# A change to a kernel

A Trainium2 kernel in raw Bass. Each change is traced through the code before it is run; then its result is given, and at the end why.

## The inputs

From the reference program:

~~~python
D_MODEL = 2048
BATCH = 1
SEQ = 256
DEPTH = 2
GRID_W = 64
CTX_LEN = 256
N_MIXERS = 2
N_SSD = (DEPTH + 1) // 2
N_MLA = DEPTH // 2
SSD_EXPAND = 2
D_INNER = SSD_EXPAND * D_MODEL
SSD_HEAD_DIM = 64
SSD_HEADS = D_INNER // SSD_HEAD_DIM
SSD_GROUPS = 8
SSD_STATE = 128
SSD_CONV = 5
SSD_CHUNK = 128
SSD_GN = SSD_GROUPS * SSD_STATE
CONV_CH = D_INNER + 2 * SSD_GN
SSD_IN = 2 * D_INNER + 2 * SSD_GN + 2 * SSD_HEADS
DT_MIN = 1e-3
DT_MAX = 1e-1
MLA_HEADS = 16
Q_RANK = 512
KV_RANK = 512
QK_NOPE = 128
QK_ROPE = 64
V_DIM = 128
MLA_GATE = MLA_HEADS * V_DIM
MLA_IN = Q_RANK + KV_RANK + QK_ROPE + MLA_GATE
ATTN_BLOCK = 128
ROPE_BASE = 10000.0
ALPHA = (2 * DEPTH) ** 0.25
BETA = (8 * DEPTH) ** -0.25
LN_EPS = 1e-5
RMS_EPS = 1e-6
kernel_name = 'hybrid_ssd_mla_deepnorm_prefix'
_drawn_inputs = setup_inputs
def setup_inputs(seed: int = 0) -> dict:
    key = jax.random.key(seed)
    ks = iter(jax.random.split(key, 40))
    def nrm(shape, scale):
        return jax.random.normal(next(ks), shape, jnp.float32) * scale
    def unif(shape, lo, hi):
        return jax.random.uniform(next(ks), shape, jnp.float32, lo, hi)
    dt0 = jnp.exp(unif((N_SSD, 2, SSD_HEADS), math.log(DT_MIN), math.log(DT_MAX)))
    return {
        'x': nrm((BATCH, SEQ, D_MODEL), 1.0),
        'c': nrm((BATCH, D_MODEL), 1.0),
        'ctx': nrm((BATCH, CTX_LEN, D_MODEL), 1.0),
        'c_ctx': nrm((D_MODEL,), 1.0),
        'ada_w': nrm((DEPTH, D_MODEL, 3 * D_MODEL), D_MODEL ** -0.5),
        'ada_b': nrm((DEPTH, 3 * D_MODEL), 0.02),
        'ln_g': 1.0 + nrm((DEPTH, D_MODEL), 0.05),
        'ln_b': nrm((DEPTH, D_MODEL), 0.02),
        'ssd_w_in': nrm((N_SSD, D_MODEL, SSD_IN), D_MODEL ** -0.5),
        'ssd_conv_w': nrm((N_SSD, SSD_CONV, CONV_CH), SSD_CONV ** -0.5),
        'ssd_conv_b': nrm((N_SSD, CONV_CH), 0.02),
        'ssd_dt_bias': dt0 + jnp.log(-jnp.expm1(-dt0)),
        'ssd_a_log': jnp.log(unif((N_SSD, 2, SSD_HEADS), 1.0, 16.0)),
        'ssd_d': 1.0 + nrm((N_SSD, SSD_HEADS), 0.1),
        'ssd_norm_w': 1.0 + nrm((N_SSD, D_INNER), 0.05),
        'ssd_w_out': nrm((N_SSD, D_INNER, D_MODEL), BETA * D_INNER ** -0.5),
        'mla_w_in': nrm((N_MLA, D_MODEL, MLA_IN), D_MODEL ** -0.5),
        'mla_q_norm': 1.0 + nrm((N_MLA, Q_RANK), 0.05),
        'mla_kv_norm': 1.0 + nrm((N_MLA, KV_RANK), 0.05),
        'mla_w_uq': nrm((N_MLA, Q_RANK, MLA_HEADS * (QK_NOPE + QK_ROPE)), Q_RANK ** -0.5),
        'mla_w_ukv': nrm((N_MLA, KV_RANK, MLA_HEADS * (QK_NOPE + V_DIM)), KV_RANK ** -0.5),
        'mla_w_o': nrm((N_MLA, MLA_GATE, D_MODEL), BETA * MLA_GATE ** -0.5),
    }
def setup_inputs(seed=0):
    import zlib
    import numpy as np
    out = dict(_drawn_inputs(seed))
    spreads = {}
    factors = {'ctx': 3.468,
     'ada_b': 5.238,
     'ssd_conv_b': 8.0,
     'ssd_d': 8.0,
     'ssd_norm_w': 5.28,
     'mla_q_norm': 8.0,
     'mla_kv_norm': 8.0}
    for name, (base, spread) in spreads.items():
        noise = np.random.default_rng([zlib.crc32(name.encode()), seed]).standard_normal(out[name].shape)
        drawn = base * np.exp(spread * noise) if base else spread * noise
        out[name] = __import__('jax').numpy.asarray(drawn.astype(out[name].dtype))
    for name, factor in factors.items():
        out[name] = (out[name] * factor).astype(out[name].dtype)
    return out
~~~

## The kernel

This version passes the check below. Parts that the changes do not touch are left out, as marked.

~~~python
from contextlib import ExitStack
import numpy as np
import concourse.bass as bass
from concourse import mybir
F32 = mybir.dt.float32
F32R = mybir.dt.float32r
ALU = mybir.AluOpType
ACT = mybir.ActivationFunctionType
AX = mybir.AxisListType
P = 128
D = 2048
KT = D // P
T = 512
TC = 256
NC = T // P
GROUPS = 8
GT = 4
HG = 8
HD = 64
TAPS = 5
RING = 4
UNIT = 1024
RANK = 512
HEADS = 16
SCALE = (128 + 64) ** -0.5
ALPHA = 4 ** 0.25
LN_EPS = 1e-5
RMS_EPS = 1e-6
DT_UNITS = 2
PROJ_UNITS = 20
WOUT_AT = DT_UNITS + GROUPS * PROJ_UNITS
WOUT_UNITS = 16
MLA_AT = WOUT_AT + 4 * WOUT_UNITS
GATE_UNITS = 32
LATENT_UNITS = 18
HEAD_AT = MLA_AT + GATE_UNITS + LATENT_UNITS
HEAD_UNITS = 7
WO_AT = HEAD_AT + 4 * HEAD_UNITS
WO_UNITS = 8
UNITS = WO_AT + 4 * WO_UNITS
SPLIT_AHEAD = 3
# ... lines 42 to 45 left out
ADAL = 64
ADA_K = D // GROUPS
ADA_UNITS = 16
ADA_DOTS = 8
CONV_AT = 0
NORM_AT = CONV_AT + GROUPS * 36
ADA0_AT = NORM_AT + 32
ADAL_AT = ADA0_AT + 32
LNG_AT = ADAL_AT + 64
LNB_AT = LNG_AT + 16
QN_AT = LNB_AT + 16
KVN_AT = QN_AT + 4
COND_AT = KVN_AT + 4
PARS = COND_AT + 32
DT_ROW, WST_ROW, ECS_ROW, ETOT_ROW, A_ROW, D_ROW = 0, 8, 16, 24, 32, 40
TAB_ROWS = 41
LINKS_PER_GROUP = 60
STEPS = [(0, 0), (0, 1), (0, 2), (0, 3), (1, 1), (1, 0), (1, 3), (1, 2)]
DIAG = [0, 1, 3, 2]
READS_STATE = [n for n in range(8) if n not in (0, 4)]
MAKES_STATE = [n for n in range(8) if n not in (3, 7)]
SUM_BANK = [3, 6]
X_BANK = [6, 7, 4, 5]
class Step:
    def __init__(self, eng, sem):
        self.eng, self.sem, self.base, self.n = eng, sem, 0, 0
    def link(self, ins):
        self.n += 1
        ins.then_inc(self.sem, 1)
        self.eng.wait_ge(self.sem, self.base + self.n)
    def enter(self, i, start, per):
        self.base, self.n = i * per + start, 0
    def leave(self, turns, start, per):
        assert self.n == per, f"{self.n} links in a turn"
        self.base, self.n = start + turns * per, 0
def program(nc, hbm):
    with ExitStack() as ctx:
        def sem(name):
            return ctx.enter_context(nc.semaphore(name))
        place = [-(-nc.sbuf_base // 32) * 32]
        def sb(name, shape, dtype=F32):
            t = nc.alloc_sbuf_tensor_at(name, [P] + shape, dtype, offset=place[0])
            place[0] += int(np.prod(shape)) * 4
            place[0] = -(-place[0] // 32) * 32
            assert place[0] <= nc.sbuf_usable_end, (name, place[0])
            return t
# ... lines 92 to 108 left out
        region_l = place[0]
# ... lines 110 to 113 left out
        place[0] = region_l
        ada = sb("ada", [2, 4, ADA_K])
        condg = sb("condg", [2, ADA_K])
        part = sb("part", [ADAL, 2])
        sz = sb("sz", [NC, T])
        pad = sb("pad", [2, 2, TC + TAPS - 1])
        xbc = sb("xbc", [6, T])
        ccur = sb("ccur", [T])
        xtok = sb("xtok", [NC, T])
        y_t = xtok
        btok = sb("btok", [NC, P])
# ... lines 125 to 136 left out
        normg = sb("normg", [4])
        place[0] = region_u
        y_all = sb("y_all", [2 * KT, T])
        place[0] = region_l
        r_c = sb("r_c", [2, D])
        r_x = sb("r_x", [2, D])
        yr_hi = sb("yr_hi", [2, 2, T], F32R)
        yr_lo = sb("yr_lo", [2, 2, T], F32R)
        region_rows = place[0]
        gate0 = sb("gate0", [2, D])
        wtmp = sb("wtmp", [2, T])
        place[0] = region_rows
# ... lines 149 to 151 left out
        place[0] = region_l
        sq = sb("sq", [2, T])
        rsd = sb("rsd", [2, T])
        gate1 = sb("gate1", [D])
        place[0] = region_l + 2 * D * 4 * 2
        gates = sb("gates", [HEADS, TC])
        cq = sb("cq", [4, TC])
        ckv = sb("ckv", [4, T])
        cq_hi = sb("cq_hi", [4, TC], F32R)
        cq_lo = sb("cq_lo", [4, TC], F32R)
        ckv_hi = sb("ckv_hi", [4, T], F32R)
        ckv_lo = sb("ckv_lo", [4, T], F32R)
        kr = sb("kr", [T])
        trig = sb("trig", [2, TC])
        rot = sb("rot", [P])
        place[0] = region_u
# ... lines 168 to 177 left out
        place[0] = region_h
        rows1 = sb("rows1", [2, D])
        ps = ctx.enter_context(nc.psum_tensor("ps", [P, 8, T], F32))
# ... lines 181 to 186 left out
        hi_ready, lo_ready, w_used = sem("hi_ready"), sem("lo_ready"), sem("w_used")
        ada0_pe, ada0_dve, ada_used = sem("ada0_pe"), sem("ada0_dve"), sem("ada_used")
        condg_loaded, condg_ready, am_ready = sem("condg_loaded"), sem("condg_ready"), sem("am_ready")
# ... lines 190 to 197 left out
        pads_clear, tile_full, tile_evac, pad_ready = (
            sem("pads_clear"), sem("tile_full"), sem("tile_evac"), sem("pad_ready"))
        conv_done, silu_done = sem("conv_done"), sem("silu_done")
        xt_full, xtok_ready, bt_full, btok_ready = (
            sem("xt_full"), sem("xtok_ready"), sem("bt_full"), sem("btok_ready"))
        cb_full, cbs_ready, slice_ready = sem("cb_full"), sem("cbs_ready"), sem("slice_ready")
# ... lines 204 to 209 left out
            sem("gated"), sem("sq_done"), sem("var_ready"), sem("root_ready"), sem("y_normed"))
        ada_taken = sem("ada_taken")
        yt_full, yt_evac, y_spilled = sem("yt_full"), sem("yt_evac"), sem("y_spilled")
        y_loaded, res_loaded = sem("y_loaded"), sem("res_loaded")
        g0_full, g0_taken, g0_taken_act = sem("g0_full"), sem("g0_taken"), sem("g0_taken_act")
        yhi_ready, ylo_ready, wo_full, wo_taken = (
            sem("yhi_ready"), sem("ylo_ready"), sem("wo_full"), sem("wo_taken"))
# ... lines 217 to 239 left out
        block = ctx.enter_context(nc.Block())
        @block.sync
        def _(sp):
            def load_unit(s, slot, first=False):
                if not first:
                    sp.wait_ge(lo_ready, s - RING + 1)
                sp.dma_start(raw[:, slot, :], hbm["stream"][s]).then_inc(raw_loaded[slot], 16)
# ... lines 247 to 270 left out
            def load_ada(g, n):
                for u in (2 * n, 2 * n + 1):
                    if u >= 2:
                        sp.wait_ge(ada_used, g * ADA_UNITS * ADA_DOTS + (u - 1) * ADA_DOTS)
                    elif not isinstance(g, int) or g > 0:
                        sp.wait_ge(ada_used, g * ADA_UNITS * ADA_DOTS + (u - 1) * ADA_DOTS)
                    sp.dma_start(ada[:, u % 2], hbm["ada"][g * ADA_UNITS + u]).then_inc(ada_loaded[u % 2], 16)
            def load_group(g, proj):
                for j in range(PROJ_UNITS):
                    if proj:
                        load_unit(DT_UNITS + PROJ_UNITS * (g + 1) + j, (DT_UNITS + j) % RING)
                    if j == 6:
                        if not isinstance(g, int) or g > 0:
                            sp.wait_ge(ada_used, g * ADA_UNITS * ADA_DOTS)
                        sp.dma_start(condg[:], hbm["cond_groups"][g].to_broadcast([P, 2, ADA_K])).then_inc(
                            condg_loaded, 16)
                    if j % 2 == 0 and j >= 8:
                        load_ada(g, j // 2 - 4)
                load_ada(g, 6)
                load_ada(g, 7)
            load_group(0, True)
            with sp.Fori(1, GROUPS - 1) as i:
                load_group(i, True)
            for s in range(WOUT_AT, WOUT_AT + RING):
                load_unit(s, s % RING)
            load_group(GROUPS - 1, False)
            sp.wait_ge(w_used, WOUT_AT)
            for g in range(GROUPS):
                if g >= GROUPS - 1:
                    sp.wait_ge(y_spilled, 16 * GROUPS)
                elif g == 0:
                    sp.wait_ge(y_spilled, 16 * (GROUPS - 1))
                sp.dma_start(y_all[:, g * GT:g * GT + GT, :], hbm["y"][g]).then_inc(y_loaded, 16)
            sp.wait_ge(y_normed, GROUPS)
            sp.wait_ge(ada_taken, GROUPS)
            for n, rows in enumerate((r_c, r_x)):
                sp.dma_start(rows[:], hbm["x_tm"][2 * n:2 * n + 2].rearrange("c p n -> p c n")).then_inc(
                    res_loaded, 16)
            with sp.Fori(0, 2) as i:
                for b in range(2):
                    for u in range(WOUT_UNITS):
                        k = b * WOUT_UNITS + u + RING
                        load_unit(WOUT_AT + k + i * 2 * WOUT_UNITS, (WOUT_AT + k) % RING)
            sp.wait_ge(wo_taken, NC * 6)
            for n in range(2):
                sp.dma_start(rows0[:, n, :], hbm["ln_rows"][0, n].to_broadcast([P, D])).then_inc(rows0_loaded, 16)
            sp.dma_start(trig[:], hbm["trig"]).then_inc(trig_loaded, 16)
            sp.dma_start(rot[:], hbm["consts"][2]).then_inc(rot_loaded, 16)
            with sp.Fori(0, (UNITS - MLA_AT - RING) // RING - 1) as i:
                for q in range(RING):
# ... lines 321 to 331 left out
        def _(pool):
            def low(s, slot):
                pool.wait_ge(hi_ready, s + 1)
                nc.gpsimd.tensor_tensor(w_lo[:, slot], raw[:, slot], w_hi[:, slot].bitcast(F32),
                                        ALU.subtract).then_inc(lo_ready, 1)
            ahead = DT_UNITS + PROJ_UNITS + SPLIT_AHEAD
            for s in range(ahead):
                low(s, s % RING)
            def group(g, proj):
                for j in range(PROJ_UNITS):
                    if proj:
                        low(g * PROJ_UNITS + (ahead + j), (ahead + j) % RING)
                    h, odd = divmod(j, 2)
                    if odd and h < 8:
                        c = DIAG[h // 2]
                        pool.wait_ge(slice_ready, g + 1)
                        pool.wait_ge(seg_full, g * 8 + h)
                        for n, a in enumerate((a_hi, a_lo)):
                            for d in range(2):
                                heads = a[:, 2 * c + d, h % 2 * 4:h % 2 * 4 + 4].bitcast(F32)
                                ins = nc.gpsimd.tensor_tensor(
                                    am[:, n, d], tri[:, d].bitcast(F32).unsqueeze(1).to_broadcast([P, 4, P]),
                                    heads.unsqueeze(2).to_broadcast([P, 4, P]), ALU.mult)
                        ins.then_inc(am_ready, 1)
            pool.wait_ge(consts_ready, 1)
            group(0, True)
            with pool.Fori(1, GROUPS - 1) as i:
                group(i, True)
            group(GROUPS - 1, False)
            at = ahead + PROJ_UNITS * (GROUPS - 1)
            with pool.Fori(0, (UNITS - at) // RING) as i:
                for q in range(RING):
                    low(i * RING + (at + q), (at + q) % RING)
# ... lines 365 to 367 left out
        def _(act):
            step = Step(act, act_step)
            def split_high(s, slot, turn=None, first=False):
                act.wait_ge(raw_loaded[slot], 16 * turn)
                if not first:
                    act.wait_ge(w_used, s - RING + 1)
                nc.scalar.activation(w_hi[:, slot], raw[:, slot], ACT.Copy).then_inc(hi_ready, 1)
# ... lines 375 to 404 left out
            def silu_tiles(g):
                for t in range(6):
                    act.wait_ge(conv_done, 6 * g + t + 1)
                    nc.scalar.activation(xbc[:, t], xbc[:, t], ACT.Silu).then_inc(silu_done, 1)
            def silu_z(g):
                for c in range(NC):
                    act.wait_ge(w_used, DT_UNITS + PROJ_UNITS * (g + 1))
                    nc.scalar.activation(sz[:, c], ps[:, c], ACT.Silu).then_inc(tile_evac, 1)
# ... lines 413 to 420 left out
                    nc.scalar.activation(xw[:], xw[:], ACT.Exp).then_inc(cs_exp, 1)
            silu_tiles(0)
            silu_z(0)
            def group(g, proj):
                for j in range(PROJ_UNITS):
                    if proj:
                        s = DT_UNITS + PROJ_UNITS + j + SPLIT_AHEAD
                        act.wait_ge(raw_loaded[s % RING], 16 * (s // RING + 1) + g * 16 * (PROJ_UNITS // RING))
                        act.wait_ge(w_used, g * PROJ_UNITS + (s - RING + 1))
                        nc.scalar.activation(w_hi[:, s % RING], raw[:, s % RING], ACT.Copy).then_inc(hi_ready, 1)
                        if j % 2 == 0 and 2 <= j < 14:
                            evac_tile(g + 1, j // 2 - 1)
                    if j == 1:
                        for c in range(NC):
                            act.wait_ge(xt_full, NC * g + c + 1)
                            act.wait_ge(y_spilled, 16 * g)
                            act.wait_ge(gated, NC * g)
                            nc.scalar.activation(xtok[:, c], ps[:, X_BANK[c]], ACT.Copy).then_inc(xtok_ready, 1)
                    if j == 2:
                        act.wait_ge(bt_full, g + 1)
                        act.wait_ge(st_full, 6 * g)
                        nc.scalar.activation(btok[:].rearrange("p c n -> p (c n)"), ps[:, 6], ACT.Copy).then_inc(btok_ready, 1)
                    if j == 3:
                        act.wait_ge(condg_loaded, 16 * g + 16)
                        nc.scalar.activation(condg[:], condg[:], ACT.Silu).then_inc(condg_ready, 1)
                    if j % 2 == 0 and 2 <= j < 18:
                        h = j // 2 - 1
                        act.wait_ge(seg_full, 8 * g + h + 1)
                        act.wait_ge(yd_full, 8 * g + max(h - 1, 0))
                        nc.scalar.activation(em[:, h % 2].rearrange("p a n -> p (a n)"), ps[:, 4 + h % 2],
                                             ACT.Exp).then_inc(decay_ready, 1)
                    if j in (13, 15, 17, 19):
                        m = (j - 13) // 2
                        c = STEPS[4 + m][1]
                        act.wait_ge(gated, NC * g + m + 1)
                        nc.scalar.activation(sz[:, c], y[:, c], ACT.Square,
                                             accum_out=stat[:, c:c + 1]).then_inc(sq_done, 1)
                act.wait_ge(var_ready, g + 1)
                nc.scalar.activation(stat[:, 8:12], stat[:, 4:8], ACT.Sqrt).then_inc(root_ready, 1)
                if proj:
                    silu_tiles(g + 1)
                    silu_z(g + 1)
                for k in range(GT):
                    act.wait_ge(yt_full, GT * g + k + 1)
                    nc.scalar.activation(y_t[:, k], ps[:, 4 + k], ACT.Copy,
                                         scale=normg[:, k:k + 1]).then_inc(yt_evac, 1)
                act.wait_ge(yt_evac, GT * g + GT)
                act.dma_start(hbm["y"][g], y_t[:]).then_inc(y_spilled, 16)
            group(0, True)
            with act.Fori(1, GROUPS - 1) as i:
                group(i, True)
            group(GROUPS - 1, False)
            act.wait_ge(y_spilled, 16 * GROUPS)
            for b in range(4):
                act.wait_ge(g0_full, b + 1)
                nc.scalar.activation(gate0[:, 0, b * T:b * T + T], ps[:, b], ACT.Copy).then_inc(g0_taken_act, 1)
            def y_high(q_next, kt, slot):
                nc.scalar.activation(yr_hi[:, slot], y_all[:, kt:kt + 2], ACT.Copy).then_inc(yhi_ready, 1)
            act.wait_ge(y_loaded, 16 * GROUPS)
            y_high(0, 0, 0)
            with act.Fori(0, 2) as i:
                for b in range(2):
                    for u in range(WOUT_UNITS):
                        s = WOUT_AT + b * WOUT_UNITS + u + SPLIT_AHEAD
                        split_high(i * 2 * WOUT_UNITS + s, s % RING, turn=i * (2 * WOUT_UNITS // RING) + (s // RING + 1))
                        y_high(None, 2 * ((u + 1) % WOUT_UNITS), (u + 1) % 2)
            act.wait_ge(lnvar_ready, 1)
            nc.scalar.activation(stat[:, 20:24], stat[:, 16:20], ACT.Sqrt).then_inc(lnroot_ready, 1)
            for k in range(KT):
                act.wait_ge(utmp_ready, KT + k + 1)
                nc.scalar.activation(u_hi[:, k], utmp1[:, k % 2], ACT.Copy).then_inc(uhi_ready, 1)
            with act.Fori(0, 4) as i:
                for t in range(4):
# ... lines 494 to 568 left out
        def _(dve):
# ... lines 570 to 650 left out
            def conv_weights(g_next):
                if isinstance(g_next, int):
                    src = par[:, CONV_AT + 36 * g_next:CONV_AT + 36 * g_next + 36]
                else:
                    src = par[:, bass.ds(g_next * 36 + CONV_AT, 36)]
                link(vec.tensor_copy(convg[:], src))
            def conv(g, t):
                out = xbc[:, t].rearrange("p (s n) -> p s n", s=2)
                dve.wait_ge(tile_evac, 10 * g + t + 1)
                if not (isinstance(g, int) and g == 0):
                    dve.wait_ge(xt_full, NC * g)
                    dve.wait_ge(bt_full, g)
                    dve.wait_ge(cb_full, g)
                link(vec.tensor_scalar(out, pad[:, t % 2, :, 0:TC], convg[:, 5 * t:5 * t + 1],
                                       convg[:, 30 + t:31 + t], ALU.mult, ALU.add))
                for j in range(1, TAPS):
                    ins = vec.scalar_tensor_tensor(out=out, in0=pad[:, t % 2, :, j:j + TC],
                                                   scalar=convg[:, 5 * t + j:5 * t + j + 1], in1=out,
                                                   op0=ALU.mult, op1=ALU.add)
                    if j < TAPS - 1:
                        link(ins)
                ins.then_inc(conv_done, 1)
            conv_weights(0)
            for t in range(6):
                conv(0, t)
            def group(g, proj):
                if isinstance(g, int):
                    src = tab[:, :, g * HG:g * HG + HG]
                    nsrc = par[:, NORM_AT + GT * g:NORM_AT + GT * g + GT]
# ... lines 680 to 706 left out
                def weighed(h):
                    c = DIAG[h // 2]
                    row = lambda d, a: gt[:, DT_ROW + 2 * c + d, h % 2 * 4 + a:h % 2 * 4 + a + 1]
                    for a in range(4):
                        ins = vec.tensor_scalar(tmp[:, a * P:a * P + P], cbs[:, 0, c], row(0, a), None, ALU.mult)
                    link(ins)
                    for a in range(4):
                        ins = vec.scalar_tensor_tensor(out=tmp[:, a * P:a * P + P], in0=cbs[:, 1, c], scalar=row(1, a),
                                                       in1=tmp[:, a * P:a * P + P], op0=ALU.mult, op1=ALU.add)
                    link(ins)
                    dve.wait_ge(decay_ready, 8 * g + h + 1)
                    vec.tensor_tensor(em[:, h % 2], em[:, h % 2], tmp[:].rearrange("p (a n) -> p a n", a=4),
                                      ALU.mult).then_inc(m_ready, 1)
                def ada_share(n):
                    if n == 0:
                        dve.wait_ge(condg_ready, g + 1)
                    dve.wait_ge(m_ready, 8 * g + n + 1)
                    for u in (2 * n, 2 * n + 1):
                        dve.wait_ge(ada_loaded[u % 2], g * 16 * (ADA_UNITS // 2) + 16 * (u // 2 + 1))
                        for t in range(4):
                            for s in range(2):
                                m = u * ADA_DOTS + 2 * t + s
                                if m >= 2:
                                    dve.wait_ge(ada_used, g * ADA_UNITS * ADA_DOTS + (m - 1))
                                vec.scalar_tensor_tensor(
                                    out=tmp[:, s * ADA_K:s * ADA_K + ADA_K], in0=ada[:, u % 2, t], scalar=1.0, in1=condg[:, s],
                                    op0=ALU.mult, op1=ALU.mult, accum_out=part[:, 4 * u + t, s:s + 1]).then_inc(ada_used, 1)
                    dve.wait_ge(ada_used, g * ADA_UNITS * ADA_DOTS + (2 * n + 2) * ADA_DOTS)
                dve.wait_ge(xtok_ready, NC * g + NC)
                dve.wait_ge(cbs_ready, g + 1)
                state_x(0)
                for n in range(8):
                    d, c = STEPS[n]
                    weighed(n)
                    if n in READS_STATE:
                        dve.wait_ge(yo_full, 6 * g + READS_STATE.index(n) + 1)
                        dve.wait_ge(m_ready, 8 * g + n + 1)
                        vec.tensor_tensor(heads(tmp[:]), heads(ps[:, 7]), per_head(ECS_ROW + 2 * c + d),
# ... lines 745 to 760 left out
                    if n % 2 == 1:
                        own = DIAG[n // 2]
                        dve.wait_ge(yd_full, 8 * g + n + 1)
                        vec.tensor_tensor(y[:, own], y[:, own], ps[:, 6], ALU.add).then_inc(yd_taken, 1)
                        dve.wait_ge(yd_taken, 4 * g + n // 2 + 1)
                    if d == 1:
                        dve.wait_ge(tile_evac, 10 * g + 7 + c)
                        vec.tensor_tensor(y[:, c], y[:, c], sz[:, c], ALU.mult).then_inc(gated, 1)
                    if proj and 1 <= n < 7:
                        conv(g + 1, n - 1)
                    if n < 7:
                        ada_share(n)
                dve.wait_ge(sq_done, NC * g + NC)
# ... lines 774 to 786 left out
                group(i, True)
            step.leave(GROUPS - 2, start, LINKS_PER_GROUP)
            group(GROUPS - 1, False)
            dve.wait_ge(y_spilled, 16 * GROUPS)
            for b in range(4):
                dve.wait_ge(g0_full, 4 + b + 1)
                vec.tensor_copy(gate0[:, 1, b * T:b * T + T], ps[:, 4 + b]).then_inc(g0_taken, 1)
            dve.wait_ge(g0_taken, 4)
            dve.wait_ge(g0_taken_act, 4)
            vec.memset(wtmp[:, 0], 0.0).then_inc(wo_taken, 2 * NC)
            def y_low(q_next, kt, slot):
                dve.wait_ge(yhi_ready, q_next)
                vec.tensor_tensor(yr_lo[:, slot], y_all[:, kt:kt + 2], yr_hi[:, slot].bitcast(F32),
                                  ALU.subtract).then_inc(ylo_ready, 1)
            y_low(1, 0, 0)
            start = step.base + step.n
            with dve.Fori(0, 2) as i:
                step.enter(i, start, 2 * NC)
                for b in range(2):
                    for u in range(WOUT_UNITS):
                        y_low(i * 2 * WOUT_UNITS + (b * WOUT_UNITS + u + 2), 2 * ((u + 1) % WOUT_UNITS), (u + 1) % 2)
                    dve.wait_ge(res_loaded, 32)
                    for c in range(NC):
                        col = bass.ds(i * 2 * T + b * T, T)
                        dve.wait_ge(w_used, i * 2 * WOUT_UNITS + (WOUT_AT + (b + 1) * WOUT_UNITS))
                        link(vec.tensor_tensor(wtmp[:, c % 2], ps[:, 4 * b + c], gate0[:, c // 2, col], ALU.mult))
                        rows = (r_c if c < 2 else r_x)[:, c % 2, col]
                        vec.scalar_tensor_tensor(out=rows, in0=rows, scalar=ALPHA, in1=wtmp[:, c % 2],
                                                 op0=ALU.mult, op1=ALU.add).then_inc(wo_taken, 1)
            step.leave(2, start, 2 * NC)
            def normalise(rows, n, var_sem, root_sem, at):
                for c in range(n):
                    for q in range(4):
                        ins = vec.bn_stats(bn[:, c, 6 * q:6 * q + 6], rows[c][:, q * T:q * T + T])
                    link(ins)
                    link(vec.bn_aggr(stat[:, 48 + 2 * c:50 + 2 * c], bn[:, c]))
                    ins = vec.tensor_scalar(stat[:, at + c:at + c + 1], stat[:, 49 + 2 * c:50 + 2 * c], LN_EPS, None, ALU.add)
                ins.then_inc(var_sem, 1)
                dve.wait_ge(root_sem, 1)
                link(vec.reciprocal(stat[:, 56:56 + n], stat[:, at + 4:at + 4 + n]))
            dve.wait_ge(wo_taken, NC * 6)
            rows = [r_c[:, 0], r_c[:, 1], r_x[:, 0], r_x[:, 1]]
            normalise(rows, 4, lnvar_ready, lnroot_ready, 16)
            for c in range(4):
# ... lines 831 to 947 left out
        def _(pe):
            mm = nc.tensor.matmul
            def product(out, lhs, rhs, first, last):
                mm(out, lhs[0], rhs[0], start=first, stop=False)
                mm(out, lhs[0], rhs[1], start=False, stop=False)
                return mm(out, lhs[1], rhs[0], start=False, stop=last)
            def weights(slot, cols):
                view = lambda w: w[:, slot].rearrange("p (k n) -> p k n", n=cols)
                return view(w_hi), view(w_lo)
# ... lines 957 to 974 left out
            def project(g, j):
                pe.wait_ge(lo_ready, PROJ_UNITS * g + (DT_UNITS + j + 1))
                slot = (DT_UNITS + j) % RING
                if j < 12:
                    t, half = divmod(j, 2)
                    w = weights(slot, P)
                    if half == 0:
                        if isinstance(g, int) and g == 0 and t < 4:
                            pe.wait_ge(dt_abs, 1)
                        else:
                            pe.wait_ge(tile_evac, 10 * g + max(t - 3, 0))
                    for k in range(8):
                        kt = half * 8 + k
                        ins = product(ps[:, t % 4], (w[0][:, k], w[1][:, k]), (u_hi[:, kt], u_lo[:, kt]),
                                      kt == 0, kt == KT - 1)
                else:
                    u = j - 12
                    w = weights(slot, T)
                    if u == 0:
                        pe.wait_ge(tile_evac, 10 * g + 6)
                    for c in range(NC):
                        for k in range(2):
                            kt = 2 * u + k
                            cols = slice(c * P, c * P + P)
                            ins = product(ps[:, c], (u_hi[:, kt, cols], u_lo[:, kt, cols]),
                                          (w[0][:, k], w[1][:, k]), kt == 0, kt == KT - 1)
                ins.then_inc(w_used, 1)
# ... lines 1002 to 1064 left out
                        ins = mm(ps[:, 6, hd * HD:hd * HD + HD], em[:, n % 2, a], xtok[:, c, hd * HD:hd * HD + HD],
                                 start=True, stop=True)
                    ins.then_inc(yd_full, 1)
            def group(g, proj):
                for j in range(PROJ_UNITS):
                    scan(g, j)
                    if proj:
                        project(g + 1, j)
                pe.wait_ge(y_normed, g + 1)
                pe.wait_ge(yd_taken, 4 * g + 4)
                for k in range(GT):
                    for c in range(NC):
                        ins = nc.tensor.transpose(ps[:, 4 + k, c * P:c * P + P], y[:, c, k * P:k * P + P], ident[:])
                    ins.then_inc(yt_full, 1)
# ... lines 1079 to 1082 left out
            group(GROUPS - 1, False)
            pe.wait_ge(ada_taken, GROUPS)
            pe.wait_ge(yt_evac, GT * GROUPS)
            pe.wait_ge(tile_evac, 10 * GROUPS)
            for s in range(2):
                for t in range(KT):
                    ins = mm(ps[:, 4 * s + t // 4, t % 4 * P:t % 4 * P + P],
                             modl[:, t, s:s + 1].to_broadcast([P, P]), ident[:], start=True, stop=True)
                    if t % 4 == 3:
                        ins.then_inc(g0_full, 1)
            with pe.Fori(0, 2) as i:
                for b in range(2):
                    pe.wait_ge(wo_taken, i * 2 * NC + (b + 1) * NC)
                    for u in range(WOUT_UNITS):
                        at = b * WOUT_UNITS + u
                        pe.wait_ge(ylo_ready, i * 2 * WOUT_UNITS + (at + 1))
                        pe.wait_ge(lo_ready, i * 2 * WOUT_UNITS + (WOUT_AT + at + 1))
                        w = weights((WOUT_AT + at) % RING, T)
                        for c in range(NC):
                            cols = slice(c * P, c * P + P)
                            for k in range(2):
                                ins = product(ps[:, 4 * b + c], (yr_hi[:, u % 2, k, cols], yr_lo[:, u % 2, k, cols]),
                                              (w[0][:, k], w[1][:, k]), u == 0 and k == 0,
                                              u == WOUT_UNITS - 1 and k == 1)
                        ins.then_inc(w_used, 1)
            pe.wait_ge(ln_ready, 4)
            for k in range(KT):
                if k >= 4:
# ... lines 1111 to 1274 left out
    def a(name):
        return np.asarray(inp[name])
# ... lines 1277 to 1287 left out
    kr = m_in[:, 1024:1088]
# ... lines 1289 to 1307 left out
    def tiles(vec):
        return vec.reshape(-1, P).T
# ... lines 1310 to 1312 left out
        cols = np.concatenate([np.arange(g * T, (g + 1) * T), inner + np.arange(g * P, (g + 1) * P),
                               inner + 1024 + np.arange(g * P, (g + 1) * P)])
# ... lines 1315 to 1331 left out
def kernel(**inputs):
# ... lines 1333 to 1336 left out
    hbm = {k[3:]: nc.dram_tensor(k, v.shape, F32, kind="ExternalInput").ap() for k, v in arrays.items()}
    hbm["y"] = nc.dram_tensor("inner_rows", (GROUPS, P, GT, T), F32, kind="Internal").ap()
    hbm["out"] = nc.dram_tensor("out", (1, TC, D), F32, kind="ExternalOutput").ap()
# ... lines 1340 to 1343 left out
~~~

## The check

Each version is built for the chip and then run in the instruction-level simulator with its race detector on. The run must end, and the outputs must be finite and agree with the reference within bounds. A version can fail by a data race, a semaphore race, a deadlock, NaN or inf, wrong values, a read of memory that it has not written, or a refusal by the build. The simulator fills memory that was never written with NaN and refuses most reads of bytes that still belong to an earlier tile.

## Change 1, to the kernel above

~~~diff
--- before.py
+++ after.py
@@ -30,6 +30,8 @@
 PROJ_UNITS = 20
 WOUT_AT = DT_UNITS + GROUPS * PROJ_UNITS
 WOUT_UNITS = 16
+EARLY = WOUT_UNITS - 2
+EARLY_FROM = 4
 MLA_AT = WOUT_AT + 4 * WOUT_UNITS
 GATE_UNITS = 32
 LATENT_UNITS = 18
@@ -116,8 +118,10 @@
         condg = sb("condg", [2, ADA_K])
         part = sb("part", [ADAL, 2])
         sz = sb("sz", [NC, T])
+        region_y = place[0]
         pad = sb("pad", [2, 2, TC + TAPS - 1])
         xbc = sb("xbc", [6, T])
+        after_xbc = place[0]
         ccur = sb("ccur", [T])
         xtok = sb("xtok", [NC, T])
         y_t = xtok
@@ -139,9 +143,11 @@
         y_all = sb("y_all", [2 * KT, T])
         place[0] = region_l
         r_c = sb("r_c", [2, D])
-        r_x = sb("r_x", [2, D])
+        place[0] = region_y
         yr_hi = sb("yr_hi", [2, 2, T], F32R)
         yr_lo = sb("yr_lo", [2, 2, T], F32R)
+        assert place[0] <= after_xbc
+        r_x = sb("r_x", [2, D])
         region_rows = place[0]
         gate0 = sb("gate0", [2, D])
         wtmp = sb("wtmp", [2, T])
@@ -153,15 +159,16 @@
         sq = sb("sq", [2, T])
         rsd = sb("rsd", [2, T])
         gate1 = sb("gate1", [D])
-        place[0] = region_l + 2 * D * 4 * 2
         gates = sb("gates", [HEADS, TC])
+        kr = sb("kr", [T])
+        assert place[0] <= region_y + 16384
+        place[0] = region_rows
         cq = sb("cq", [4, TC])
         ckv = sb("ckv", [4, T])
         cq_hi = sb("cq_hi", [4, TC], F32R)
         cq_lo = sb("cq_lo", [4, TC], F32R)
         ckv_hi = sb("ckv_hi", [4, T], F32R)
         ckv_lo = sb("ckv_lo", [4, T], F32R)
-        kr = sb("kr", [T])
         trig = sb("trig", [2, TC])
         rot = sb("rot", [P])
         place[0] = region_u
@@ -210,7 +217,7 @@
             sem("gated"), sem("sq_done"), sem("var_ready"), sem("root_ready"), sem("y_normed"))
         ada_taken = sem("ada_taken")
         yt_full, yt_evac, y_spilled = sem("yt_full"), sem("yt_evac"), sem("y_spilled")
-        y_loaded, res_loaded = sem("y_loaded"), sem("res_loaded")
+        y_loaded, res_loaded = [sem(f"y_loaded{g}") for g in range(GROUPS - 1)], sem("res_loaded")
         g0_full, g0_taken, g0_taken_act = sem("g0_full"), sem("g0_taken"), sem("g0_taken_act")
         yhi_ready, ylo_ready, wo_full, wo_taken = (
             sem("yhi_ready"), sem("ylo_ready"), sem("wo_full"), sem("wo_taken"))
@@ -279,6 +286,8 @@
                 for j in range(PROJ_UNITS):
                     if proj:
                         load_unit(DT_UNITS + PROJ_UNITS * (g + 1) + j, (DT_UNITS + j) % RING)
+                    elif RING <= j - EARLY_FROM < EARLY:
+                        load_unit(WOUT_AT + j - EARLY_FROM, (WOUT_AT + j - EARLY_FROM) % RING)
                     if j == 6:
                         if not isinstance(g, int) or g > 0:
                             sp.wait_ge(ada_used, g * ADA_UNITS * ADA_DOTS)
@@ -293,25 +302,29 @@
                 load_group(i, True)
             for s in range(WOUT_AT, WOUT_AT + RING):
                 load_unit(s, s % RING)
+            sp.wait_ge(w_used, WOUT_AT)
+            for g in range(GROUPS - 1):
+                if g == GROUPS - 2:
+                    sp.wait_ge(y_spilled, 16 * (GROUPS - 1))
+                elif g == 0:
+                    sp.wait_ge(y_spilled, 16 * (GROUPS - 2))
+                sp.dma_start(y_all[:, g * GT:g * GT + GT, :], hbm["y"][g]).then_inc(y_loaded[g], 16)
             load_group(GROUPS - 1, False)
-            sp.wait_ge(w_used, WOUT_AT)
-            for g in range(GROUPS):
-                if g >= GROUPS - 1:
-                    sp.wait_ge(y_spilled, 16 * GROUPS)
-                elif g == 0:
-                    sp.wait_ge(y_spilled, 16 * (GROUPS - 1))
-                sp.dma_start(y_all[:, g * GT:g * GT + GT, :], hbm["y"][g]).then_inc(y_loaded, 16)
+            late = WOUT_AT + EARLY
+            for s in range(late, late + RING):
+                load_unit(s, s % RING)
             sp.wait_ge(y_normed, GROUPS)
             sp.wait_ge(ada_taken, GROUPS)
             for n, rows in enumerate((r_c, r_x)):
                 sp.dma_start(rows[:], hbm["x_tm"][2 * n:2 * n + 2].rearrange("c p n -> p c n")).then_inc(
                     res_loaded, 16)
-            with sp.Fori(0, 2) as i:
-                for b in range(2):
-                    for u in range(WOUT_UNITS):
-                        k = b * WOUT_UNITS + u + RING
-                        load_unit(WOUT_AT + k + i * 2 * WOUT_UNITS, (WOUT_AT + k) % RING)
-            sp.wait_ge(wo_taken, NC * 6)
+            turns, rest = divmod(MLA_AT - late, RING)
+            with sp.Fori(0, turns) as i:
+                for q in range(RING):
+                    load_unit(i * RING + (late + RING + q), (late + q) % RING)
+            for s in range(MLA_AT + RING - rest, MLA_AT + RING):
+                load_unit(s, s % RING)
+            sp.wait_ge(wo_taken, NC * 4)
             for n in range(2):
                 sp.dma_start(rows0[:, n, :], hbm["ln_rows"][0, n].to_broadcast([P, D])).then_inc(rows0_loaded, 16)
             sp.dma_start(trig[:], hbm["trig"]).then_inc(trig_loaded, 16)
@@ -339,8 +352,6 @@
                 low(s, s % RING)
             def group(g, proj):
                 for j in range(PROJ_UNITS):
-                    if proj:
-                        low(g * PROJ_UNITS + (ahead + j), (ahead + j) % RING)
                     h, odd = divmod(j, 2)
                     if odd and h < 8:
                         c = DIAG[h // 2]
@@ -353,12 +364,17 @@
                                     am[:, n, d], tri[:, d].bitcast(F32).unsqueeze(1).to_broadcast([P, 4, P]),
                                     heads.unsqueeze(2).to_broadcast([P, 4, P]), ALU.mult)
                         ins.then_inc(am_ready, 1)
+                    if proj:
+                        low(g * PROJ_UNITS + (ahead + j), (ahead + j) % RING)
+                    elif 0 <= j - EARLY_FROM < EARLY:
+                        s = WOUT_AT + SPLIT_AHEAD + j - EARLY_FROM
+                        low(s, s % RING)
             pool.wait_ge(consts_ready, 1)
             group(0, True)
             with pool.Fori(1, GROUPS - 1) as i:
                 group(i, True)
             group(GROUPS - 1, False)
-            at = ahead + PROJ_UNITS * (GROUPS - 1)
+            at = WOUT_AT + SPLIT_AHEAD + EARLY
             with pool.Fori(0, (UNITS - at) // RING) as i:
                 for q in range(RING):
                     low(i * RING + (at + q), (at + q) % RING)
@@ -421,8 +437,23 @@
                     nc.scalar.activation(xw[:], xw[:], ACT.Exp).then_inc(cs_exp, 1)
             silu_tiles(0)
             silu_z(0)
+            def y_high(u):
+                u = u % WOUT_UNITS
+                nc.scalar.activation(yr_hi[:, u % 2], y_all[:, 2 * u:2 * u + 2], ACT.Copy).then_inc(yhi_ready, 1)
             def group(g, proj):
                 for j in range(PROJ_UNITS):
+                    if not proj and j == EARLY_FROM - 1:
+                        act.wait_ge(bt_full, GROUPS)
+                        act.wait_ge(cbs_ready, GROUPS)
+                        act.wait_ge(y_loaded[0], 16)
+                        y_high(0)
+                    if not proj and 0 <= j - EARLY_FROM < EARLY:
+                        u = j - EARLY_FROM
+                        s = WOUT_AT + u + SPLIT_AHEAD
+                        split_high(s, s % RING, turn=s // RING + 1)
+                        if u + 1 < EARLY:
+                            act.wait_ge(y_loaded[(u + 1) // 2], 16)
+                            y_high(u + 1)
                     if proj:
                         s = DT_UNITS + PROJ_UNITS + j + SPLIT_AHEAD
                         act.wait_ge(raw_loaded[s % RING], 16 * (s // RING + 1) + g * 16 * (PROJ_UNITS // RING))
@@ -462,28 +493,29 @@
                     silu_z(g + 1)
                 for k in range(GT):
                     act.wait_ge(yt_full, GT * g + k + 1)
-                    nc.scalar.activation(y_t[:, k], ps[:, 4 + k], ACT.Copy,
-                                         scale=normg[:, k:k + 1]).then_inc(yt_evac, 1)
-                act.wait_ge(yt_evac, GT * g + GT)
-                act.dma_start(hbm["y"][g], y_t[:]).then_inc(y_spilled, 16)
+                    dst = y_t[:, k] if proj else y_all[:, GT * g + k]
+                    nc.scalar.activation(dst, ps[:, 4 + k], ACT.Copy, scale=normg[:, k:k + 1]).then_inc(yt_evac, 1)
+                if proj:
+                    act.wait_ge(yt_evac, GT * g + GT)
+                    act.dma_start(hbm["y"][g], y_t[:]).then_inc(y_spilled, 16)
             group(0, True)
             with act.Fori(1, GROUPS - 1) as i:
                 group(i, True)
             group(GROUPS - 1, False)
-            act.wait_ge(y_spilled, 16 * GROUPS)
+            act.wait_ge(yt_evac, GT * GROUPS)
+            y_high(EARLY)
             for b in range(4):
                 act.wait_ge(g0_full, b + 1)
-                nc.scalar.activation(gate0[:, 0, b * T:b * T + T], ps[:, b], ACT.Copy).then_inc(g0_taken_act, 1)
-            def y_high(q_next, kt, slot):
-                nc.scalar.activation(yr_hi[:, slot], y_all[:, kt:kt + 2], ACT.Copy).then_inc(yhi_ready, 1)
-            act.wait_ge(y_loaded, 16 * GROUPS)
-            y_high(0, 0, 0)
-            with act.Fori(0, 2) as i:
-                for b in range(2):
-                    for u in range(WOUT_UNITS):
-                        s = WOUT_AT + b * WOUT_UNITS + u + SPLIT_AHEAD
-                        split_high(i * 2 * WOUT_UNITS + s, s % RING, turn=i * (2 * WOUT_UNITS // RING) + (s // RING + 1))
-                        y_high(None, 2 * ((u + 1) % WOUT_UNITS), (u + 1) % 2)
+                nc.scalar.activation(gate0[:, 0, b * T:b * T + T], ps[:, 4 + b], ACT.Copy).then_inc(g0_taken_act, 1)
+            for u in range(EARLY, WOUT_UNITS):
+                s = WOUT_AT + u + SPLIT_AHEAD
+                split_high(s, s % RING, turn=s // RING + 1)
+                y_high(u + 1)
+            with act.Fori(0, 3) as i:
+                for u in range(WOUT_UNITS):
+                    s = WOUT_AT + WOUT_UNITS + u + SPLIT_AHEAD
+                    split_high(i * WOUT_UNITS + s, s % RING, turn=i * (WOUT_UNITS // RING) + (s // RING + 1))
+                    y_high(u + 1)
             act.wait_ge(lnvar_ready, 1)
             nc.scalar.activation(stat[:, 20:24], stat[:, 16:20], ACT.Sqrt).then_inc(lnroot_ready, 1)
             for k in range(KT):
@@ -673,6 +705,11 @@
             conv_weights(0)
             for t in range(6):
                 conv(0, t)
+            def y_low(count, u):
+                dve.wait_ge(yhi_ready, count)
+                u = u % WOUT_UNITS
+                vec.tensor_tensor(yr_lo[:, u % 2], y_all[:, 2 * u:2 * u + 2], yr_hi[:, u % 2].bitcast(F32),
+                                  ALU.subtract).then_inc(ylo_ready, 1)
             def group(g, proj):
                 if isinstance(g, int):
                     src = tab[:, :, g * HG:g * HG + HG]
@@ -738,6 +775,8 @@
                 for n in range(8):
                     d, c = STEPS[n]
                     weighed(n)
+                    if not proj and 2 * n < EARLY:
+                        y_low(2 * n + 1, 2 * n)
                     if n in READS_STATE:
                         dve.wait_ge(yo_full, 6 * g + READS_STATE.index(n) + 1)
                         dve.wait_ge(m_ready, 8 * g + n + 1)
@@ -766,8 +805,10 @@
                     if d == 1:
                         dve.wait_ge(tile_evac, 10 * g + 7 + c)
                         vec.tensor_tensor(y[:, c], y[:, c], sz[:, c], ALU.mult).then_inc(gated, 1)
-                    if proj and 1 <= n < 7:
-                        conv(g + 1, n - 1)
+                    if proj and n < 6:
+                        conv(g + 1, n)
+                    if not proj and 2 * n + 1 < EARLY:
+                        y_low(2 * n + 2, 2 * n + 1)
                     if n < 7:
                         ada_share(n)
                 dve.wait_ge(sq_done, NC * g + NC)
@@ -787,33 +828,35 @@
                 group(i, True)
             step.leave(GROUPS - 2, start, LINKS_PER_GROUP)
             group(GROUPS - 1, False)
-            dve.wait_ge(y_spilled, 16 * GROUPS)
+            for u in range(EARLY, WOUT_UNITS):
+                y_low(u + 1, u)
             for b in range(4):
                 dve.wait_ge(g0_full, 4 + b + 1)
                 vec.tensor_copy(gate0[:, 1, b * T:b * T + T], ps[:, 4 + b]).then_inc(g0_taken, 1)
+            for u in range(2):
+                y_low(WOUT_UNITS + u + 1, u)
             dve.wait_ge(g0_taken, 4)
             dve.wait_ge(g0_taken_act, 4)
-            vec.memset(wtmp[:, 0], 0.0).then_inc(wo_taken, 2 * NC)
-            def y_low(q_next, kt, slot):
-                dve.wait_ge(yhi_ready, q_next)
-                vec.tensor_tensor(yr_lo[:, slot], y_all[:, kt:kt + 2], yr_hi[:, slot].bitcast(F32),
-                                  ALU.subtract).then_inc(ylo_ready, 1)
-            y_low(1, 0, 0)
+            dve.wait_ge(res_loaded, 32)
+            def add_block(block, bank):
+                col = bass.ds(block * T, T)
+                for c in range(NC):
+                    dve.wait_ge(w_used, block * WOUT_UNITS + (WOUT_AT + WOUT_UNITS))
+                    link(vec.tensor_tensor(wtmp[:, c % 2], ps[:, bank + c], gate0[:, c // 2, col], ALU.mult))
+                    rows = (r_c if c < 2 else r_x)[:, c % 2, col]
+                    vec.scalar_tensor_tensor(out=rows, in0=rows, scalar=ALPHA, in1=wtmp[:, c % 2],
+                                             op0=ALU.mult, op1=ALU.add).then_inc(wo_taken, 1)
+            add_block(0, 0)
             start = step.base + step.n
-            with dve.Fori(0, 2) as i:
-                step.enter(i, start, 2 * NC)
-                for b in range(2):
-                    for u in range(WOUT_UNITS):
-                        y_low(i * 2 * WOUT_UNITS + (b * WOUT_UNITS + u + 2), 2 * ((u + 1) % WOUT_UNITS), (u + 1) % 2)
-                    dve.wait_ge(res_loaded, 32)
-                    for c in range(NC):
-                        col = bass.ds(i * 2 * T + b * T, T)
-                        dve.wait_ge(w_used, i * 2 * WOUT_UNITS + (WOUT_AT + (b + 1) * WOUT_UNITS))
-                        link(vec.tensor_tensor(wtmp[:, c % 2], ps[:, 4 * b + c], gate0[:, c // 2, col], ALU.mult))
-                        rows = (r_c if c < 2 else r_x)[:, c % 2, col]
-                        vec.scalar_tensor_tensor(out=rows, in0=rows, scalar=ALPHA, in1=wtmp[:, c % 2],
-                                                 op0=ALU.mult, op1=ALU.add).then_inc(wo_taken, 1)
-            step.leave(2, start, 2 * NC)
+            with dve.Fori(1, 3) as i:
+                step.enter(i - 1, start, NC)
+                for u in range(WOUT_UNITS):
+                    y_low(i * WOUT_UNITS + (u + 3), u + 2)
+                add_block(i, 4)
+            step.leave(2, start, NC)
+            for u in range(WOUT_UNITS - 2):
+                y_low(3 * WOUT_UNITS + u + 3, u + 2)
+            add_block(3, 4)
             def normalise(rows, n, var_sem, root_sem, at):
                 for c in range(n):
                     for q in range(4):
@@ -824,7 +867,7 @@
                 ins.then_inc(var_sem, 1)
                 dve.wait_ge(root_sem, 1)
                 link(vec.reciprocal(stat[:, 56:56 + n], stat[:, at + 4:at + 4 + n]))
-            dve.wait_ge(wo_taken, NC * 6)
+            dve.wait_ge(wo_taken, NC * 4)
             rows = [r_c[:, 0], r_c[:, 1], r_x[:, 0], r_x[:, 1]]
             normalise(rows, 4, lnvar_ready, lnroot_ready, 16)
             for c in range(4):
@@ -1065,9 +1108,26 @@
                         ins = mm(ps[:, 6, hd * HD:hd * HD + HD], em[:, n % 2, a], xtok[:, c, hd * HD:hd * HD + HD],
                                  start=True, stop=True)
                     ins.then_inc(yd_full, 1)
+            def wout_unit(block, u, bank):
+                pe.wait_ge(ylo_ready, block * WOUT_UNITS + (u + 1))
+                pe.wait_ge(lo_ready, block * WOUT_UNITS + (WOUT_AT + u + 1))
+                w = weights((WOUT_AT + u) % RING, T)
+                for c in range(NC):
+                    if u == 0 and bank:
+                        pe.wait_ge(wo_taken, block * NC + (c + 1 - NC))
+                    cols = slice(c * P, c * P + P)
+                    for k in range(2):
+                        ins = product(ps[:, bank + c], (yr_hi[:, u % 2, k, cols], yr_lo[:, u % 2, k, cols]),
+                                      (w[0][:, k], w[1][:, k]), u == 0 and k == 0,
+                                      u == WOUT_UNITS - 1 and k == 1)
+                ins.then_inc(w_used, 1)
             def group(g, proj):
                 for j in range(PROJ_UNITS):
                     scan(g, j)
+                    if not proj and 0 <= j - EARLY_FROM < EARLY:
+                        if j == EARLY_FROM:
+                            pe.wait_ge(tile_evac, 10 * GROUPS)
+                        wout_unit(0, j - EARLY_FROM, 0)
                     if proj:
                         project(g + 1, j)
                 pe.wait_ge(y_normed, g + 1)
@@ -1083,28 +1143,19 @@
             group(GROUPS - 1, False)
             pe.wait_ge(ada_taken, GROUPS)
             pe.wait_ge(yt_evac, GT * GROUPS)
-            pe.wait_ge(tile_evac, 10 * GROUPS)
             for s in range(2):
+                if s == 1:
+                    pe.wait_ge(g0_taken_act, 4)
                 for t in range(KT):
-                    ins = mm(ps[:, 4 * s + t // 4, t % 4 * P:t % 4 * P + P],
+                    ins = mm(ps[:, 4 + t // 4, t % 4 * P:t % 4 * P + P],
                              modl[:, t, s:s + 1].to_broadcast([P, P]), ident[:], start=True, stop=True)
                     if t % 4 == 3:
                         ins.then_inc(g0_full, 1)
-            with pe.Fori(0, 2) as i:
-                for b in range(2):
-                    pe.wait_ge(wo_taken, i * 2 * NC + (b + 1) * NC)
-                    for u in range(WOUT_UNITS):
-                        at = b * WOUT_UNITS + u
-                        pe.wait_ge(ylo_ready, i * 2 * WOUT_UNITS + (at + 1))
-                        pe.wait_ge(lo_ready, i * 2 * WOUT_UNITS + (WOUT_AT + at + 1))
-                        w = weights((WOUT_AT + at) % RING, T)
-                        for c in range(NC):
-                            cols = slice(c * P, c * P + P)
-                            for k in range(2):
-                                ins = product(ps[:, 4 * b + c], (yr_hi[:, u % 2, k, cols], yr_lo[:, u % 2, k, cols]),
-                                              (w[0][:, k], w[1][:, k]), u == 0 and k == 0,
-                                              u == WOUT_UNITS - 1 and k == 1)
-                        ins.then_inc(w_used, 1)
+                wout_unit(0, EARLY + s, 0)
+            pe.wait_ge(g0_taken, 4)
+            with pe.Fori(1, 4) as i:
+                for u in range(WOUT_UNITS):
+                    wout_unit(i, u, 4)
             pe.wait_ge(ln_ready, 4)
             for k in range(KT):
                 if k >= 4:
~~~

### Trace

1. Hunks in diff order.
- Constants: `EARLY = 14`, `EARLY_FROM = 4`.
- Layout: `yr_hi`/`yr_lo` go onto `pad`/`xbc`. `r_x`, `gate0`, `wtmp`, `gates`, `kr` and the `cq` family move.
- `y_loaded` becomes seven semaphores.
- SP: `y_all` is loaded before the last `load_group`, and output-weight units 4..13 load inside it; later loads are renumbered.
- Pool: `low` follows the `am` block and is also called in the last group; `at` changes.
- ACT: `y_high` and `split_high` run in the last group; group 7 is evacuated straight into `y_all`; the gate uses banks 4-7.
- DVE: `y_low` runs in the last group; `conv` moves from step n+1 to n; `add_block` replaces the loop; `wo_taken` totals 16.
- PE: `wout_unit` goes in banks 0-3 during the last scan; later blocks use banks 4-7.

2. Bytes from `region_l`: `ada` 8192, `condg` 2048, `part` 512 and `sz` 8192 give `region_y` = 18944. `pad` is 2·2·260·4 = 4160 and `xbc` 12288, together 16448. `yr_hi` + `yr_lo` are 16384, so the assert holds. `r_c` ends at 16384, below `region_y`. `r_x` runs 35328..51712, so `region_rows` = 51712 (formerly 49152). `gates` runs 16384..32768 and `kr` to 34816 ≤ 35328. From `cq` through `rot` is 39424 bytes, ending at 91136 against 90624 before. Growth is 512 bytes there; the total cannot be formed.

3. Does `yr_hi` overwrite live `xbc`? ACT writes `yr_hi` over bytes 0..8191 of `region_y`, which are `pad` and tiles 0 and 1. ACT has waited for all four `xt_full` at j=1, and at j=3 for `bt_full` and `cbs_ready`. `yr_lo` covers the later tiles and is written by DVE, after `yhi_ready`, which follows those waits. The last convs are earlier on DVE, and `silu_tiles(7)` is earlier on ACT. Any copy into `ccur` is in left-out lines; `conv` already overwrote `xbc` behind the xt, bt and cb waits, and these remain.

4. `conv(g+1, n)` at step n: has the tile been evacuated? `evac_tile(g+1, t)` is at ACT j=2t+2, ahead of that same j's Exp. `weighed(n)` waits for `decay_ready` 8g+n+1, from j=2n+2. So n=0 uses j=2, n=3 j=8, n=5 j=12, each evacuation preceding. bt is waited for by ACT in the same j=2. Where `conv_weights(g+1)` is called is left out; `LINKS_PER_GROUP` is unaffected.

5. Is `y_all` free and filled? SP waits `w_used` 162, hence the last projection reading `u_hi`/`u_lo`. It then waits `y_spilled` 96 for groups 0..5 and 112 for group 6. The next spill cannot be issued until ACT at j=1 has waited 16·g, so 96 cannot be met by mixed DMAs. These waits precede `load_group(7)`; group 6 needs ada 6 and units up to 164, already issued (loads reach 165). No cycle there.
`y_high(u+1)` waits `y_loaded[(u+1)//2]`: u+1=0 uses [0], 7 uses [3], 13 uses [6] and reads tiles 26, 27. Tiles 28..31 are ACT's own writes, with `yt_evac` 32 waited before `y_high(14)`.

6. Slot reuse of `yr_hi`. `split_high(s)` with s=162+u+3 waits `w_used` 162+u, so `wout_unit(u-1)` is complete; `y_high(u+1)` then overwrites slot (u-1)%2. For u=0, slot 1 is fresh. At u=13 the wait covers unit 12, so `y_high(14)` is free to use slot 0. `y_low` follows `yhi_ready`, so the same fact covers `yr_lo`. The Trainium skill states that matmuls complete in program order, so the increment on the last one covers the unit.

7. Can the last group cycle? PE runs `scan(j)`, then `wout_unit(j-4)`. Unit 2n (j=2n+4) needs `y_low(2n)`, after `weighed(n)`, needing Exp at ACT j=2n+2 and `y_high(2n)` at ACT j=2n+3; that waits only for unit 2n-2 at PE j=2n+2. Unit 2n+1 (j=2n+5) needs the end of DVE step n, and `yd_full` n+1 if n is odd. Product 7 must be issued by scan(19)=2·7+5, which agrees with issue by scan 2n+5; the exact positions are in the left-out `scan`. Trip n=5: `gated` 2 precedes `y_low(11)`, so Square at j=15 does not hold it. Last, n=6: `y_low(13)` needs `y_high(13)` at ACT j=16, which waits for unit 11, PE j=15. The chain descends.

8. SP in that group: unit 4+k is loaded at j=8+k. `load_ada(n)` waits for DVE share n-1, so unit 5+2n follows share n-1; ACT wants it at j=6+2n, later than the Exp for step n-1 at j=2n. Pool's `low` of unit j-1 comes after `am` at j, which needs seg h-1; PE uses that unit three positions later. Moving `low` after `am` makes no cycle on these lines.

9. Banks 0-3. PE waits `tile_evac` 80, all z readers finished. The first `ylo_ready` also carries `cbs_ready` 8. Ordinary groups keep tile and z products in 0-3 beside the scan, so the scan must keep out of live ones; what `scan` puts in bank 3 before j=6 is left out. The gate uses 4-7 after `yt_evac` 32; s=1 waits `g0_taken_act` 4, and block 1 waits `g0_taken` 4. Each write after a read is closed.

10. Tail. PE: s=0 gates, unit 14, s=1 gates, unit 15. ACT: `y_high(14)`, four copies, split then `y_high(15)`, split (waits unit 14) then `y_high(16)`. DVE: `y_low` 14 and 15, copies on `g0_full` 5..8, then counts 17 and 18. Count 18 needs unit 15 done, which of the `y_low` counts needs only 16. No cycle.
`add_block(b)` waits `w_used` 178+16b; PE block 2 chunk c waits `wo_taken` 4+c+1, which is block 1's chunk c. Loop links are NC per trip and `leave(2, start, NC)` agrees. `y_low` counts in the loop, i=1: 19..34 with u 2..17; i=2: 35..50; then 51..64. All match index+1.

11. Numbering. `late` = 176, slot 0; `MLA_AT` = 226, so `turns`, `rest` = 12, 2: units 180..227, then 228..229, as before. Pool `at` = 179 follows 165..178. 336-179 leaves remainder 1, formerly 3 from 165; the remainder loop is left out, though one had to exist for 3.

12. Residual loads: SP waits `y_normed` 8 and `ada_taken` 8 before `r_c` and `r_x`; `sz`, `part` and `xtok` readers precede these, and the group-6 spill was waited at 112. `res_loaded` 32 is the sum of both DMAs, so no partial count passes. `rows0` follows `wo_taken` 16, the last read of `gate0`. `trig` stands 36864 above `region_rows`, formerly 38912; the buffers of lines 149-151 under it are left out. Removing the memset loses only a seed count, since `wtmp` is written before it is read.

13. No fault appears on the printed lines. The riskiest access is the early product with `yr_hi`/`yr_lo` over `xbc` in banks 0-3, closed by `act.wait_ge(bt_full, GROUPS)`, the `cbs_ready` wait and `tile_evac` 80. What remains is the unseen `scan` order (a deadlock if a product came later) and hidden layout. The forecast is a pass.

Verdict before the run: it passes the check (chance of passing: 75 in 100).

### Result

The version deadlocked.

~~~text
DeadlockException: Deadlock detected!
simulate(): machine quiescent with 9 timeline(s) still parked — deadlock:
  Core 0: SP waits for DVE, DVE waits for ACT, ACT waits for SP.
  The program has branches, so an instruction said to be still to come may never run.
  Core 0: SP is stuck at I-718 (DMACopy, kernel.py:284): ada_used (Sem120) is 992 and must be >= 1000. DVE I-5174 (TensorScalarPtr, kernel.py:768) would add 1, but comes 11 instructions after I-5156, where DVE is stuck; 31 more instructions would add to it.
  Core 0: DVE is stuck at I-5156 (TensorTensor, kernel.py:711): yhi_ready (Sem185) is 12 and must be >= 13. ACT I-1982 (Activation, kernel.py:442) would add 1, but comes 2 instructions after I-1979, where ACT is stuck; 20 more instructions would add to it.
  Core 0: ACT is stuck at I-1979 (EventSemaphore, just before kernel.py:390): raw_loaded0 (Sem105) is 704 and must be >= 720. SP I-722 (DMACopy, kernel.py:253) would add 16, but comes 2 instructions after I-718, where SP is stuck; 4 more instructions would add to it.
  Core 0: PL is stuck at I-1223 (TensorTensor, kernel.py:348): hi_ready (Sem115) is 176 and must be >= 177. ACT I-1980 (Activation, kernel.py:390) would add 1, but comes 1 instruction after I-1979, where ACT is stuck; 87 more instructions would add to it.
  Core 0: PE is stuck at I-9053 (EventSemaphore, just
~~~

## Trying a fix

SP stops in `load_ada(7, 7)`: 1000 = 7·128 + 13·8, so u = 14, which needs the first half of share 6; 992 is shares 0 to 5. DVE at step n=6 stops in `y_low(13, 12)`, before that share. The thirteenth `y_high` sits at ACT j=15, behind `split_high(176)`, turn 176//4+1 = 45, so `raw_loaded[0]` 720. SP loads 176 only in the `late` loop, after `load_ada` 7. The condition `RING <= j - EARLY_FROM < EARLY` ends at unit 175, yet ACT splits `SPLIT_AHEAD` further, to 178. `y_high(13)` repeats the slip with 177. A repair must issue 176 and 177 before `load_ada(g, 7)`; positions j=18 and 19 exist for them. Unit 178 may stay behind it, since share 6 does not need it. The PE line of the message is cut.

~~~diff
--- before.py
+++ after.py
@@ -287,5 +287,5 @@
                     if proj:
                         load_unit(DT_UNITS + PROJ_UNITS * (g + 1) + j, (DT_UNITS + j) % RING)
-                    elif RING <= j - EARLY_FROM < EARLY:
+                    elif j - EARLY_FROM >= RING:
                         load_unit(WOUT_AT + j - EARLY_FROM, (WOUT_AT + j - EARLY_FROM) % RING)
                     if j == 6:
@@ -311,5 +311,5 @@
                 sp.dma_start(y_all[:, g * GT:g * GT + GT, :], hbm["y"][g]).then_inc(y_loaded[g], 16)
             load_group(GROUPS - 1, False)
-            late = WOUT_AT + EARLY
+            late = WOUT_AT + PROJ_UNITS - EARLY_FROM
             for s in range(late, late + RING):
                 load_unit(s, s % RING)
~~~

Units 166..177 now load inside the group. Their last waits, `lo_ready` 173 and 174, rest on products 6 and 7, hence on DVE step 3, before the shares that SP awaits next. `late` is 178: 178..181, then twelve turns for 182..229 and no remainder, so each unit loads once in its slot. Unit 178 waits only for share 6. The remaining risk is a hidden fault in the tail, such as `r_x` over left-out buffers. Chance of passing: 71 in 100.

The patched version passed the check.

The run confirms that this order of loads ends the deadlock and passes the check; the patched version was not run on a chip. It cures the fault and keeps the early products. Both hunks ran together, so neither is proven alone. "Unit 178 waits only for share 6" is too narrow: its load also waits for `lo_ready` 175. "A repair must" is too strong: moving both `y_low` calls of step 6 behind `ada_share(6)` is another candidate, untested and resting on the left-out `scan`.

## Why change 1 failed

The rule comes from the code: a queue runs in program order, so a load issued behind a wait cannot help to meet that wait. Before the change ACT split no weight unit and DVE ran no `y_low` in the last group, so the ada shares there waited for no output-weight load that SP issues in or after `load_group(GROUPS - 1, False)`. A chip would hang too (not run): the Trainium skill lists an unsatisfiable set of semaphore waits as a cause of kernel hangs.

The trace in hindsight. Step 7 is the deciding false one. It says `y_high(2n)` "waits only for unit 2n-2", yet before it ACT runs `split_high`, which first does `act.wait_ge(raw_loaded[slot], 16 * turn)`. That edge to SP was dropped, so "The chain descends" was unproved.

Step 8 had the right pair, early loads against `load_ada` and ACT, and its "ACT wants it at j=6+2n" is correct for units SP loads early. It never set the last unit loaded against the last unit wanted, 162 + 13 + 3 = 178. Step 11 recorded that `late` starts at 176 but checked only slots and totals, not when SP reaches it.

Following step 7's chain through its last trip, n = 6, with the raw load included would have closed the cycle. Step 13's "No fault appears on the printed lines" is false, since the waits of SP, DVE and ACT that close the cycle are all printed. It put the remaining deadlock risk on the order of `scan`, the wrong place. The patched version leaves the printed order of products against `scan` untouched and passes.

To carry over. When weight units are consumed early inside another loop, compare the last unit the producer loads there with the last one the splitter wants, lookahead (`SPLIT_AHEAD`) included, and follow any unit left over past every wait that precedes its load on the issuing queue.
